# A change to a kernel

A Trainium2 kernel in raw Bass. Each change is traced through the code before it is run; then its result is given, and at the end why.

## The inputs

From the reference program:

~~~python
D_MODEL = 2048
BATCH = 1
SEQ = 256
DEPTH = 1
HEAD_DIM = 128
N_SB_HEADS = 8
N_DSA_HEADS = 8
N_IDX_HEADS = 16
IDX_DIM = 64
ROPE_THETA = 500000.0
ROPE_DIM = HEAD_DIM // 4
IDX_ROPE_DIM = IDX_DIM // 4
MAX_TOPK = 256
D_FF = 5632
CONV_WIDTH = 3
Q_BLOCK = 128
EPS = 1e-6
SB_W = N_SB_HEADS * HEAD_DIM
DSA_W = N_DSA_HEADS * HEAD_DIM
IDX_QW = N_IDX_HEADS * IDX_DIM
IN_SPLITS = (SB_W, SB_W, SB_W, DSA_W, DSA_W, DSA_W, IDX_QW, IDX_DIM, N_IDX_HEADS, D_MODEL, D_MODEL)
IN_COLS = sum(IN_SPLITS)
IN_OFFSETS = tuple(int(v) for v in np.cumsum(IN_SPLITS)[:-1])
kernel_name = "hybrid_stickbreak_dsa_convffn"
_drawn_inputs = setup_inputs
def setup_inputs(seed: int = 0) -> dict:
    key = jax.random.key(seed)
    ks = jax.random.split(key, 13)
    f32 = jnp.float32
    x = jax.random.normal(ks[0], (BATCH, SEQ, D_MODEL), f32)
    positions = jnp.broadcast_to(jnp.arange(SEQ, dtype=jnp.int32), (BATCH, SEQ))
    attn_norm_g = 1.0 + 0.02 * jax.random.normal(ks[1], (D_MODEL,), f32)
    w_in = jax.random.normal(ks[2], (D_MODEL, IN_COLS), f32) * D_MODEL ** -0.5
    q_norm_g = 1.0 + 0.02 * jax.random.normal(ks[3], (HEAD_DIM,), f32)
    k_norm_g = 1.0 + 0.02 * jax.random.normal(ks[4], (HEAD_DIM,), f32)
    w_branch = jax.random.normal(ks[5], (SB_W + DSA_W, D_MODEL), f32) * SB_W ** -0.5
    w_out = jax.random.normal(ks[6], (D_MODEL, D_MODEL), f32) * D_MODEL ** -0.5
    ffn_norm_g = 1.0 + 0.02 * jax.random.normal(ks[7], (D_MODEL,), f32)
    w_up = jax.random.normal(ks[8], (D_MODEL, 2 * D_FF), f32) * D_MODEL ** -0.5
    conv_w = jax.random.normal(ks[9], (CONV_WIDTH, 2 * D_FF), f32) * CONV_WIDTH ** -0.5
    conv_b = 0.01 * jax.random.normal(ks[10], (2 * D_FF,), f32)
    w_down = jax.random.normal(ks[11], (D_FF, D_MODEL), f32) * D_FF ** -0.5
    return {"x": x, "positions": positions, "attn_norm_g": attn_norm_g, "w_in": w_in,
            "q_norm_g": q_norm_g, "k_norm_g": k_norm_g, "w_branch": w_branch, "w_out": w_out,
            "ffn_norm_g": ffn_norm_g, "w_up": w_up, "conv_w": conv_w, "conv_b": conv_b,
            "w_down": w_down}
def setup_inputs(seed=0):
    import zlib
    import numpy as np
    out = dict(_drawn_inputs(seed))
    spreads = {}
    factors = {'attn_norm_g': 3.152, 'q_norm_g': 8.0, 'k_norm_g': 8.0, 'ffn_norm_g': 3.947, 'conv_b': 8.0}
    for name, (base, spread) in spreads.items():
        noise = np.random.default_rng([zlib.crc32(name.encode()), seed]).standard_normal(out[name].shape)
        drawn = base * np.exp(spread * noise) if base else spread * noise
        out[name] = __import__('jax').numpy.asarray(drawn.astype(out[name].dtype))
    for name, factor in factors.items():
        out[name] = (out[name] * factor).astype(out[name].dtype)
    return out
~~~

## The kernel

This version passes the check below. Parts that the changes do not touch are left out, as marked.

~~~python
import math
from collections import namedtuple
import numpy as np
import concourse.bass as bass
from concourse import mybir
from contextlib import ExitStack
def hybrid_layer(nc, x, positions, attn_norm_g, w_in, q_norm_g, k_norm_g, w_branch, w_out,
                 ffn_norm_g, w_up, conv_w, conv_b, w_down, out):
    f32 = mybir.dt.float32
    f32r = mybir.dt.float32r
    i32 = mybir.dt.int32
    ACT = mybir.ActivationFunctionType
    ALU = mybir.AluOpType
    AX = mybir.AxisListType
    ds = bass.ds
    P = 128
# ... lines 17 to 30 left out
    GRP = 512
# ... lines 32 to 34 left out
    SLOTS = 4
# ... lines 36 to 43 left out
    Step = namedtuple("Step", "m pair made chunk raw")
# ... lines 45 to 59 left out
    def block_steps(orders, chunk, raw):
        table = []
        for b, order in orders.items():
            for kind, pair in order:
                made = pair if kind == "summed" else None
                table.append(Step(b, pair, made, chunk, raw + 2 * len(table)))
# ... lines 66 to 75 left out
    ROW_RAWS = 2 * len(ROW_STEPS)
# ... lines 77 to 87 left out
    ROW_SLOT = [(q + SLOTS) % (SLOTS + 2) for q in range(ROW_RAWS)]
    ROW_SLOT += [q if q < SLOTS else q % SLOTS if q >= OUT_RAWS - SLOTS else q % (SLOTS + 2)
                 for q in range(OUT_RAWS)]
    def first_turn(q):
        if q < ROW_RAWS:
            return ROWS_AT[2] // SLOTS if ROW_SLOT[q] < SLOTS else 0
        return C_OUT // SLOTS - ROW_SAVED if ROW_SLOT[q] < SLOTS else ROW_LOADS
    ROW_TURN = [first_turn(q)
                + ROW_SLOT[ROW_RAWS if q >= ROW_RAWS else 0:q + 1].count(ROW_SLOT[q])
                for q in range(ROW_RAWS + OUT_RAWS)]
    ROW_BEFORE = [max([o for o in range(ROW_RAWS if q >= ROW_RAWS else 0, q)
                       if ROW_SLOT[o] == ROW_SLOT[q]], default=None)
# ... lines 100 to 103 left out
    S_BATCHES = 2 * S_PAIRS // 2
    NU = FF // GRP
    C_DOWN = C_UP + NU * 2 * CPG
    PAIRS = FT // 2
    Batch = namedtuple("Batch", "pair count whole_at diff_at rest_at hi_at lo_at")
    BATCHES = [Batch(8, 2, (1, 1), (2, 0), (2, 1), (3, 1), (4, 0)),
               Batch(10, 2, (5, 0), (5, 1), (6, 0), (6, 1), (7, 0)),
               Batch(12, 2, (9, 0), (10, 2), (12, 2), (13, 0), (14, 2)),
               Batch(0, 2, (19, 0), (19, 1), (20, 0), (21, 0), (21, 1)),
               Batch(2, 2, (25, 2), (27, 2), (29, 2), (30, 0), (31, 2))]
    SUMMED = [b.pair + j for b in BATCHES for j in range(b.count)]
    def down_steps():
        first = [(0, k, None) for k in range(8)]
        for i in range(6):
            first += [(0, SUMMED[i], i), (0, 14 + i, None)]
        first += [(0, k, None) for k in (20, 21)]
        rest = [k for k in range(PAIRS) if k not in SUMMED]
        second = [(1, rest[0], None)]
        for i in range(10):
            second += [(1, SUMMED[i], i), (1, rest[i + 1], None)]
        second += [(1, rest[11], None)]
        table, chunk = [], C_DOWN
        for i, (m, pair, made) in enumerate(first + second):
            table.append(Step(m, pair, made, chunk, 2 * i))
            chunk += 2 if made is None else 4
        assert all(sorted(s.pair for s in table if s.m == m) == [*range(PAIRS)] for m in range(2))
        return table, chunk
    STEPS, C_END = down_steps()
    WIDE_FROM = 20
    RAW_SLOT = [q % SLOTS if q < WIDE_FROM else (q - WIDE_FROM) % (SLOTS + 2)
                for q in range(2 * len(STEPS))]
    RAW_TURN = [(C_DOWN // SLOTS - ROW_SAVED - OUT_SAVED if RAW_SLOT[q] < SLOTS
                 else ROW_LOADS + OUT_EXTRA) + RAW_SLOT[:q + 1].count(RAW_SLOT[q])
                for q in range(2 * len(STEPS))]
    RAW_BEFORE = [max([o for o in range(q) if RAW_SLOT[o] == RAW_SLOT[q]], default=None)
                  for q in range(2 * len(STEPS))]
    S_LIST = [s for s in STEPS if s.made is not None]
    S_COUNT = {s: i for i, s in enumerate(S_LIST)}
    S_LAST = [[s for s in S_LIST if s.m == m][-1] for m in range(2)]
    P_END = [STEPS[PAIRS].chunk, C_END]
    ORDER = [["11p1", "12v5", "22v5", "u2", "u3", "11p2", "12v3", "21q4", "22e8", "12u2", "21u3",
              "22u3"],
             ["11p1", "12v5", "22v5", "u2", "u3", "12u2", "21u3", "22u3", "11p2", "12v3", "21q4",
              "22e8", "22f8"]]
    def summed(m, name):
        return len(ORDER[0]) * m + ORDER[m].index(name) + 1
    for first in (C_ROWS, C_HEADS, C_GATES, C_BRANCH, C_OUT, C_UP, C_DOWN):
        assert first % SLOTS == 0
    NONCAUSAL, TAKEN, MASKED = -1e38, -3e38, -1e30
    ROUND = 1.5 * 2.0 ** 23
    TWO_PI_A, TWO_PI_B = 6.28125, 0.00193500518798828125
    TWO_PI_C = 2 * math.pi - TWO_PI_A - TWO_PI_B
    SIN_MAX = 3.1415925
    FREQS = [float(np.float32(500000.0) ** np.float32(-i / HALF)) for i in range(HALF)]
    ctx = ExitStack()
    with ctx:
        KB = 1024
        ARENA = 206 * KB
        arena = ctx.enter_context(nc.sbuf_tensor("arena", [P, ARENA // 4], f32))
        base = nc.lookup_mloc(arena).addr
        def at(name, shape, offset, dtype=f32):
            assert offset + 4 * int(np.prod(shape)) <= ARENA
            return nc.alloc_sbuf_tensor_at(name, [P, *shape], dtype, offset=base + offset)
        def sem(name):
            return ctx.enter_context(nc.semaphore(name))
        hT = at("hT", [KT, 2 * S], 0, f32r)
        mT = at("mT", [KT, 2 * S], 0, f32r)
        tok = at("tok", [NB, TH, BLOCK], 32 * KB)
        gates = at("gates", [2 * KT, S], 72 * KB)
        diag = at("diag", [TH, P], 72 * KB)
        y = at("y", [TH, D], 88 * KB)
        ffT = at("ffT", [FT, 2 * S], 0, f32r)
# ... lines 176 to 182 stand in the diff
        params = at("params", [2 * KT + 4 * 2 * FT], 184 * KB + 512)
        A0 = 186 * KB
        neg_tri = at("neg_tri", [P], A0)
        neg_one = at("neg_one", [P], A0 + 512)
        qk_gain = at("qk_gain", [2, HD], A0 + 1024)
        tail = at("tail", [TH, TAIL], A0 + 2048)
        wix = at("wix", [TH, NI], A0 + 2688)
        cos_d = at("cos_d", [4, 2 * HALF], A0 + 2816)
        sin_d = at("sin_d", [4, 2 * HALF], A0 + 3328)
        cos_i = at("cos_i", [TH, 2 * IHALF], A0 + 3840)
        sin_i = at("sin_i", [TH, 2 * IHALF], A0 + 3968)
        bias = at("bias", [KEYS], A0 + 4096)
        scores = at("scores", [KEYS], A0 + 5632)
        probT = at("probT", [KEYS], A0 + 5632)
        W0 = A0 + 7 * KB
        part = [at(f"part{i}", [S], W0 + i * KB) for i in range(4)]
        sb_q = at("sb_q", [S], W0 + 4 * KB)
        sb_k = at("sb_k", [S], W0 + 5 * KB)
        ds_qk = at("ds_qk", [2 * S], W0 + 6 * KB)
        sb_v = at("sb_v", [TH, HD], W0 + 8 * KB)
        ds_v = at("ds_v", [TH, HD], W0 + 9 * KB)
        partb = [at(f"partb{i}", [S], W0 + (4 + i) * KB) for i in range(4)]
        rms_row = at("rms_row", [S], A0 + 17 * KB)
        one = at("one", [P], A0 + 18 * KB)
        Z0 = A0 + 19 * KB
        ss = at("ss", [TH, 4], Z0)
        var2 = at("var2", [TH], Z0 + 32)
        inv2 = at("inv2", [TH], Z0 + 64)
        warm = at("warm", [1], Z0 + 288)
        rstd2 = at("rstd2", [TH], Z0 + 96)
        top = at("top", [2], Z0 + 128)
        ntop = at("ntop", [2], Z0 + 160)
        psum_e = at("psum_e", [2], Z0 + 192)
        pinv = at("pinv", [2], Z0 + 224)
        sb_scale = at("sb_scale", [1], Z0 + 256)
        ikT = at("ikT", [S], 104 * KB, f32r)
        ikT_lo = at("ikT_lo", [S], 126 * KB, f32r)
        iqT_lo = at("iqT_lo", [2, S], 128 * KB, f32r)
        iq = at("iq", [TH, 4, ID], 106 * KB)
        iqT = at("iqT", [2, S], 108 * KB, f32r)
        relu = [at(f"relu{i}", [2, KEYS], (110 + 3 * i) * KB) for i in range(2)]
        rot_i = at("rot_i", [2, TH, 4, 2 * IHALF], 116 * KB)
        tailT = at("tailT", [S], 125 * KB)
        rows_in = at("rows_in", [6, P], 118 * KB)
        freq = at("freq", [HALF], 121 * KB)
        ang = at("ang", [2, TH, HALF], 121 * KB + 256)
        turn = at("turn", [2, TH, HALF], 121 * KB + 512)
        trig = at("trig", [2, TH, HALF], 121 * KB + 768)
        pos_i = at("pos_i", [TH], 122 * KB, i32)
        pos_f = at("pos_f", [TH], 122 * KB + 64)
        k_ix = at("k_ix", [TH, 2, ID], 123 * KB)
        rot_k = at("rot_k", [2, TH, 2, 2 * IHALF], 124 * KB)
        junk = at("junk", [TH, D], 32 * KB)
        left_s = [at("left_h", [S_PAIRS, 4, 2, P], 88 * KB, f32r),
                  at("left_m", [OUT_SUMMED, 4, 2, P], 48 * KB, f32r)]
        whole_s = [at("whole_h", [2, 2, S], 74 * KB), at("whole_m", [2, 2, S], 64 * KB)]
# ... lines 239 to 246 stand in the diff
                   for b in BLOCK_END}
        near_out = [at(f"near_out{o}", [GRP], (32 + 2 * o) * KB) for o in range(4)]
        sq = at("sq", [4, 2, HD], 72 * KB)
        qn = at("qn", [4, 2, HD], 76 * KB)
        rot_d = at("rot_d", [2, 4, 2, 2 * HALF], 80 * KB)
        ms = at("ms", [8], 82 * KB)
        inv = at("inv", [8], 82 * KB + 64)
        rstd = at("rstd", [8], 82 * KB + 128)
        best = at("best", [2, 8], 82 * KB + 192)
        soft = at("soft", [KEYS], 64 * KB)
        stay = at("stay", [KEYS], 64 * KB + 1536)
        stay_hi = at("stay_hi", [KEYS], 40 * KB, f32r)
        stay_lo = at("stay_lo", [KEYS], 40 * KB + 1536, f32r)
        neg_tri_r = at("neg_tri_r", [P], 43 * KB, f32r)
        neg_one_r = at("neg_one_r", [P], 43 * KB + 512, f32r)
        stick = at("stick", [KEYS], 64 * KB + 3072)
        logit = at("logit", [KEYS], 64 * KB + 4608)
        prob = at("prob", [KEYS], 64 * KB + 6144)
        sig = [[at(f"sig{b}{i}", [S], (32 + 4 * b + i) * KB) for i in range(4)] for b in range(2)]
        br = [[at(f"br{b}{i}", [S], (40 + 4 * b + i) * KB) for i in range(4)] for b in range(2)]
        junk2 = at("junk2", [TH, GRP], 40 * KB)
        U0 = A0
        u = [[at(f"u{b}{i}", [S + 2], U0 + (4 * b + i) * 1056) for i in range(4)]
             for b in range(2)]
# ... lines 271 to 278 stand in the diff
        leftb = [at(f"leftb{b}", [2, 3, 2, P], left_at[b], f32r) for b in range(len(BATCHES))]
        whole = [at(f"whole{b}", [2, 2, S], left_at[b]) for b in range(len(BATCHES))]
        left_raw = [at(f"left_raw{b}", [2, 4, P], (104, 108, 192, 192, 192)[b] * KB)
                    for b in range(len(BATCHES))]
        u2_sum = at("u2_sum", [GRP], 196 * KB)
        u3_sum = at("u3_sum", [GRP], 198 * KB)
        def ff_pairs(k, n):
            return ffT[:, 2 * k:2 * (k + n), :].rearrange("p (b k) (q s) -> p b k q s", b=n, q=2)
        banks = [ctx.enter_context(nc.psum_tensor(f"bank{i}", [P, 512], f32)) for i in range(8)]
        A, B = banks[:4], banks[4:]
        DIRECT, PARTIAL = (A, B), (B, A)
        NEAR = {2: B, 3: A, 4: B, 5: A, 6: B}
        FAR = {2: A, 3: B, 4: A, 5: B, 6: A}
        FAR_ORDER = (0, 1, 3, 2)
        SCORE_BANKS = ((B[1], B[2]), (B[3], B[0]))
        def stage(step):
            return int(step.m in OUT_BLOCKS)
        def left_pairs(i):
            src, k, n = (hT, mT)[i // 2], 2 * (i % 2), left_count(i)
            return src[:, 2 * k:2 * (k + n), :].rearrange("p (b k) (q s) -> p b k q s", b=n, q=2)
        def left_count(i):
            return min(2, (S_PAIRS, OUT_SUMMED)[i // 2] - 2 * (i % 2))
        w_landed = [sem(f"w_landed{i}") for i in range(SLOTS + 2)]
        hi_done = sem("hi_done")
        lo_done = sem("lo_done")
        hi_first = sem("hi_first")
        lo_first = sem("lo_first")
        w_used = sem("w_used")
        x_in = [sem(f"x_in{i}") for i in range(2 * TH)]
        pos_in = sem("pos_in")
        small_in = sem("small_in")
        conv_in = sem("conv_in")
        gain_in = sem("gain_in")
        x_again = sem("x_again")
        const_set = sem("const_set")
        const_sel = sem("const_sel")
        scale_set = sem("scale_set")
        rows_zero = sem("rows_zero")
        freq_set = sem("freq_set")
        warm_set = sem("warm_set")
        trig_step = sem("trig_step")
        angle_done = sem("angle_done")
        sin_done = sem("sin_done")
        cos_set = sem("cos_set")
        ss_done = sem("ss_done")
        var_done = sem("var_done")
        inv_done = sem("inv_done")
        rstd_done = sem("rstd_done")
        params_T = sem("params_T")
        params_done = sem("params_done")
        xT_full = sem("xT_full")
        xT_hi = sem("xT_hi")
        xT_lo = sem("xT_lo")
        tailT_half = sem("tailT_half")
        tailT_done = sem("tailT_done")
        tail_full = sem("tail_full")
        tok_full = sem("tok_full")
        tok_done = sem("tok_done")
        wix_done = sem("wix_done")
        row_joined = sem("row_joined")
        kix_a = sem("kix_a")
        kix_b = sem("kix_b")
        kix_done = sem("kix_done")
        kixT_full = sem("kixT_full")
        ikT_hi = sem("ikT_hi")
        iqT_hi = sem("iqT_hi")
        ikT_done = sem("ikT_done")
        score_zero = sem("score_zero")
        iq_rot = sem("iq_rot")
        iq_done = sem("iq_done")
        iqT_full = sem("iqT_full")
        iqT_done = sem("iqT_done")
        sc_full = sem("sc_full")
        relu_done = sem("relu_done")
        score_add = sem("score_add")
        score_masked = sem("score_masked")
        best_done = sem("best_done")
        taken_done = sem("taken_done")
        bias_raw = sem("bias_raw")
        bias_done = sem("bias_done")
        sq_done = sem("sq_done")
# ... lines 360 to 430 left out
        sum13_done = sem("sum13_done")
# ... lines 432 to 456 left out
        def _(sp):
            def load(slot, dst, src):
                sp.dma_start(dst, src).then_inc(w_landed[slot], 16)
            def load_group(c0, w, step, col, n=CPG, width=GRP, per=CK):
                for j in range(n):
                    wait_alone(sp, lo_done, c0 + j - AHEAD + step)
                    rows = w[j * per * P:(j + 1) * per * P, ds(col, width)]
                    load(j % SLOTS, raw[j % SLOTS][:, :].rearrange("p (k c) -> p k c", k=per),
                         rows.rearrange("(k p) c -> p k c", p=P))
            for half in range(2):
# ... lines 467 to 471 left out
                for c in range(C_ROWS // 2 * half, C_ROWS // 2 * (half + 1)):
                    rows = w_in[c * TAIL_CK * P:(c + 1) * TAIL_CK * P, TAIL_AT:TAIL_AT + TAIL]
                    load(c, raw[c][:, 0:TAIL_CK * TAIL].rearrange("p (k c) -> p k c", k=TAIL_CK),
# ... lines 475 to 479 left out
            def load_step(step, w, col):
                for k in range(2):
                    q = step.raw + k
                    slot, old = ROW_SLOT[q], ROW_BEFORE[q]
                    if old is not None:
                        was = (ROW_STEPS + OUT_STEPS)[old // 2]
                        wait_alone(sp, lo_done, was.chunk + old % 2 + 1)
                        if was.made is not None:
                            wait_alone(sp, (sum13_done, sum4_done)[old % 2],
                                       ROW_S.index(was) + 1)
                    elif slot < SLOTS:
                        wait_alone(sp, lo_done, (ROWS_AT[2], C_OUT)[stage(step)] - SLOTS + slot + 1)
                    elif stage(step):
                        wait_alone(sp, sig_done, 8 * 4)
                    kt = 2 * step.pair + k
                    load(slot, raw_s[stage(step)][slot][:, :],
# ... lines 496 to 509 left out
            for i, step in enumerate(STEPS):
                for k in range(2):
                    q = step.raw + k
# ... lines 513 to 517 left out
                    else:
                        was = STEPS[old // 2]
                        wait_alone(sp, lo_done, was.chunk + old % 2 + 1)
                        if was.made is not None:
                            wait_alone(sp, (sum13_done, sum4_done)[old % 2],
                                       len(ROW_S) + S_COUNT[was] + 1)
                    kt = 2 * step.pair + k
                    load(RAW_SLOT[q], raw_down[RAW_SLOT[q]][:, :],
# ... lines 526 to 539 left out
        def _(act):
            def split(c0, step=0, slots=1, width=2 * GRP):
# ... lines 542 to 547 left out
                act.activation(hi[s][:, 0:width], raw[s][:, 0:width], ACT.Copy)\
# ... lines 549 to 583 left out
            for k in range(CK):
                cols = slice(k * GRP, (k + 1) * GRP)
                act.activation(hi[0][:, cols], raw[0][:, cols], ACT.Copy)\
# ... lines 587 to 596 left out
            def chunk_hi(c):
# ... lines 598 to 601 left out
                if step.made is None or k < 2:
                    q = step.raw + k
                    src = raw_s[stage(step)][ROW_SLOT[q]]
                    act.wait_ge(w_landed[ROW_SLOT[q]], 16 * ROW_TURN[q])
                elif k == 2:
                    src = ssum13[stage(step)]
                    act.wait_ge(sum13_done, ROW_S.index(step) + 1)
                else:
                    src = ssum24[stage(step)]
# ... lines 611 to 877 left out
            def weights_in(q):
                act.wait_ge(w_landed[RAW_SLOT[q]], 16 * RAW_TURN[q])
                return raw_down[RAW_SLOT[q]]
# ... lines 881 to 891 left out
            def down_plain(i, step):
                for k in range(2):
                    if step.chunk + k >= C_DOWN + AHEAD:
                        down_hi(step.chunk + k, weights_in(step.raw + k))
                    between(i, k)
            def down_summed(i, step):
                down_hi(step.chunk, weights_in(step.raw), GRP)
                down_hi(step.chunk + 1, weights_in(step.raw + 1))
                act.wait_ge(sum13_done, len(ROW_S) + S_COUNT[step] + 1)
                down_hi(step.chunk + 2, sum13)
# ... lines 902 to 921 left out
        def _(dve):
            def split(c0, step=0, slots=1, width=2 * GRP):
                s = c0 % SLOTS
                dve.wait_ge(hi_done, c0 + 1 + SLOTS * slots * step)
                dve.tensor_tensor(lo[s][:, 0:width], raw[s][:, 0:width],
# ... lines 927 to 964 left out
                    then(dve.tensor_scalar(turn[:, q, :, :], ang[:, q, :, :], 1.0 / (2 * math.pi),
                                           0.25 * q, ALU.mult, ALU.add))
                then(dve.tensor_scalar(turn[:, :, :, :], turn[:, :, :, :], ROUND, None, ALU.add))
                then(dve.tensor_scalar(turn[:, :, :, :], turn[:, :, :, :], -ROUND, None, ALU.add))
                def flat(t):
                    return t[:, :, :, :].rearrange("p a b c -> p (a b c)")
                for piece in (TWO_PI_A, TWO_PI_B, TWO_PI_C):
                    then(dve.scalar_tensor_tensor(flat(ang), flat(turn), -piece, flat(ang),
                                                  ALU.mult, ALU.add))
                then(dve.tensor_scalar(ang[:, 1, :, :], ang[:, 1, :, :], math.pi / 2, None,
                                       ALU.add))
                dve.tensor_scalar(flat(ang), flat(ang), SIN_MAX, -SIN_MAX, ALU.min, ALU.max)\
                    .then_inc(angle_done, 1)
            dve.wait_ge(params_done, 1)
            for c in range(C_ROWS):
                if c == C_ROWS - 1:
                    split(c, width=TAIL_CK * TAIL)
                transposed_lo(hT, 0, 0, range(TAIL_CK * c, TAIL_CK * (c + 1)))
                if c < C_ROWS - 1:
                    split(c, width=TAIL_CK * TAIL)
            for k in range(CK):
                cols = slice(k * GRP, (k + 1) * GRP)
                if k == 0:
                    dve.wait_ge(hi_first, 1)
                else:
                    dve.wait_ge(hi_done, C_ROWS + 1)
                dve.tensor_tensor(lo[0][:, cols], raw[0][:, cols], hi[0][:, cols].bitcast(f32),
                                  ALU.subtract).then_inc(lo_first if k == 0 else lo_done, 1)
            for c in range(C_ROWS + 1, C_ROWS + AHEAD):
                split(c)
            dve.wait_ge(tailT_half, 1)
            dve.tensor_tensor(tailT[0:TAIL, :], A[2][0:TAIL, 0:S], tailT[0:TAIL, :], ALU.add)\
                .then_inc(tailT_done, 1)
            def tables():
                dve.wait_ge(sin_done, 1)
                for r in range(4):
                    for e in range(2):
                        dve.tensor_copy(cos_d[:, r, e * HALF:(e + 1) * HALF], trig[:, 1, r % 2, :])\
                            .then_inc(cos_set, 1)
                        dve.tensor_scalar(sin_d[:, r, e * HALF:(e + 1) * HALF],
                                          trig[:, 0, r % 2, :], (-1.0, 1.0)[e], None, ALU.mult)\
                            .then_inc(cos_set, 1)
                for e in range(2):
                    cols = slice(e * IHALF, (e + 1) * IHALF)
                    dve.tensor_copy(cos_i[:, :, cols], trig[:, 1, :, 0:HALF:2])\
                        .then_inc(cos_set, 1)
                    dve.tensor_scalar(sin_i[:, :, cols], trig[:, 0, :, 0:HALF:2],
                                      (-1.0, 1.0)[e], None, ALU.mult).then_inc(cos_set, 1)
            halves = ((0, 0, P), (1, P, KEYS))
            def chunk_lo(c):
                if c not in PART:
                    split(c)
                    return
                (step, k), s = PART[c], c % SLOTS
                if step.made is None or k < 2:
                    src = raw_s[stage(step)][ROW_SLOT[step.raw + k]]
                else:
                    src = (ssum13, ssum24)[k - 2][stage(step)]
                width = GRP if step.made is not None and k == 0 else 2 * GRP
                dve.wait_ge(hi_done, c + 1)
                dve.tensor_tensor(lo[s][:, 0:width], src[:, 0:width],
                                  hi[s][:, 0:width].bitcast(f32), ALU.subtract)\
                    .then_inc(lo_done, 1)
            def weight_sums(c):
                for n, step in enumerate(ROW_S):
                    first_at = step.chunk - (1 if stage(step) else 2)
                    second_at = step.chunk + (1 if stage(step) and step.made == 1
                                              else 0 if stage(step) else -1)
                    b1, b2 = [raw_s[stage(step)][ROW_SLOT[step.raw + k]] for k in range(2)]
                    s13, s24 = ssum13[stage(step)], ssum24[stage(step)]
                    if c == first_at:
                        for q in (step.raw, step.raw + 1):
                            dve.wait_ge(w_landed[ROW_SLOT[q]], 16 * ROW_TURN[q])
# ... lines 1038 to 1046 stand in the diff
                            dve.wait_ge(lo_done, ROW_S[n - 1].chunk + 4)
                        dve.tensor_tensor(s24[:, 0:GRP], s13[:, 0:GRP], b2[:, GRP:2 * GRP],
                                          ALU.add).then_inc(sum2_done, 1)
                        dve.wait_ge(sum2_done, n + 1)
                        dve.tensor_tensor(s24[:, GRP:2 * GRP], s24[:, 0:GRP], b2[:, 0:GRP],
                                          ALU.add).then_inc(sum4_done, 1)
            def sums_whole(i):
                a = left_pairs(i).bitcast(f32)
                if i < 2:
                    dve.wait_ge(xT_lo, KT)
                else:
                    dve.wait_ge(mT_done, 4 * (i - 1))
                dve.tensor_tensor(whole_s[i // 2][:, 0:left_count(i), :, :], a[:, :, :, 0, :],
                                  a[:, :, :, 1, :], ALU.add).then_inc(whole_done, 1)
            def sums_diff(i):
                f, d = [x_[i // 2][:, 0:left_count(i)] for x_ in (whole_s, left_sraw)]
                if i:
                    dve.wait_ge(left_done, i)
                dve.wait_ge(whole_done, i + 1)
                dve.tensor_tensor(d[:, :, 0, :], f[:, :, 0, P:S], f[:, :, 1, P:S], ALU.subtract)\
                    .then_inc(left1_raw, 1)
                dve.tensor_tensor(d[:, :, 2, :], f[:, :, 0, 0:P], f[:, :, 0, P:S], ALU.subtract)
            def sums_rest(i):
                f, d = [x_[i // 2][:, 0:left_count(i)] for x_ in (whole_s, left_sraw)]
                dve.wait_ge(left1_raw, i + 1)
                dve.tensor_tensor(d[:, :, 1, :], d[:, :, 0, :], f[:, :, 0, 0:P], ALU.subtract)\
                    .then_inc(left2_raw, 1)
                dve.wait_ge(left2_raw, i + 1)
                dve.tensor_tensor(d[:, :, 3, :], d[:, :, 1, :], f[:, :, 1, 0:P], ALU.add)\
                    .then_inc(left4_raw, 1)
            def sums_lo(i):
                at_, n = 2 * (i % 2), left_count(i)
                left = left_s[i // 2]
                dve.wait_ge(left_hi, i + 1)
                dve.tensor_tensor(left[:, at_:at_ + n, :, 1, :], left_sraw[i // 2][:, 0:n, :, :],
                                  left[:, at_:at_ + n, :, 0, :].bitcast(f32), ALU.subtract)\
                    .then_inc(left_done, 1)
            def first_block(i):
                if i == 0:
                    dve.wait_ge(const_sel, 2)
                    mean_squares(0, 2)
                if i == 2:
                    rms_diagonal(0)
                if i == 3:
                    angles()
                if i == 4:
                    dve.wait_ge(tok_done, TH)
                    dve.tensor_scalar(wix[:, :, :], tail[:, :, ID:TAIL], IDX_SCALE, None,
                                      ALU.mult).then_inc(wix_done, 1)
                if i == 6:
                    tables()
                if i == 7:
                    sums_whole(0)
                if i == 8:
                    sums_diff(0)
                if i == 9:
                    sums_rest(0)
                if i == 11:
                    sums_lo(0)
                if i == 12:
                    dve.wait_ge(ikT_hi, 1)
                    dve.tensor_tensor(ikT_lo[:, :], B[0][:, 0:S], ikT[:, :].bitcast(f32),
                                      ALU.subtract).then_inc(ikT_done, 1)
                if i == 12:
                    sums_whole(1)
                if i == 13:
                    sums_diff(1)
                if i == 14:
                    sums_rest(1)
            def index_block(i):
                for p, first in enumerate(INDEX_AT):
                    if i == first + 1:
                        dve.wait_ge(iqT_hi, p + 1)
# ... lines 1120 to 1356 left out
                    for o in ((0, 1), (2, 3))[c - OUT_AT[1] - 16]:
                        out_near(o)
                if c == C_UP + 1:
                    transposed_lo(h2T, KT, 1, range(4), A)
                if c == C_UP + 2:
                    dve.wait_ge(row_joined, ROW_JOINS + 20)
                    for o in range(4):
                        wait_full(dve, down_full, 4, 4, o, C_UP)
                        out_add(1, o, NEAR[NB + 1][o][:, :])
            dve.wait_ge(pad_zero, 8)
            def u_sum(b, n, ct):
                ready, full_at, done = ((part_done, 64, col_done), (bpart_done, 16, bcol_done))[b]
                dve.wait_ge(ready, full_at + 4 * n + ct + 1)
                dve.tensor_tensor(u[b][ct][:, 2:S + 2], (A, B)[b][ct][:, 0:S],
                                  u[b][ct][:, 2:S + 2], ALU.add).then_inc(done, 1)
            def neighbours(b, n, ct):
                e = 4 * n + ct
                w2, w1, w0 = ((gate_w2, gate_w1, gate_w0), (val_w2, val_w1, val_w0))[b]
                for k, before, done in ((1, w2, w1), (0, w1, w0)):
                    column = 2 * KT + 2 * FT * k + b * FT
                    dve.wait_ge(before, e + 1)
                    dve.scalar_tensor_tensor(conv[b][ct % 2][:, :], u[b][ct][:, k:k + S],
                                             params[:, ds(column + e, 1)], conv[b][ct % 2][:, :],
                                             ALU.mult, ALU.add).then_inc(done, 1)
            def ff_lo(n, ct):
                e = 4 * n + ct
                dve.wait_ge(ffT_hi, e + 1)
                dve.tensor_tensor(ffT[:, ds(e, 1), S:2 * S], conv[1][ct % 2][:, :].unsqueeze(1),
                                  ffT[:, ds(e, 1), 0:S].bitcast(f32), ALU.subtract)\
                    .then_inc(ffT_done, 1)
            def up_step(n, j):
                if j < 4:
                    u_sum(1, n - 1, j)
                at_ = (4, 6, 8, 10) if n is not NU else (4, 6, 8, 11)
                if j in at_:
                    ff_lo(n - 1, at_.index(j))
                at_ = (1, 3, 5, 7) if n is not NU else (1, 3, 5, 8)
                if j in at_:
                    neighbours(1, n - 1, at_.index(j))
            def gate_step(n, j):
                if j < 4:
                    u_sum(0, n, j)
                if j % 2:
                    neighbours(0, n, j // 2)
            def up_body(n, before):
                for j in range(2 * CPG):
                    if not before and 1 <= j < 7:
                        transposed_lo(h2T, KT, 1, [2 * j + 2, 2 * j + 3])
                    split(C_UP + AHEAD + j, n, 2 * CPG // SLOTS)
                    if before:
                        up_step(n, j)
                    elif j == 3:
                        mean_squares(1, 4)
                    elif j == 5:
                        rms_diagonal(1)
                    if j >= CPG:
                        gate_step(n, j - CPG)
            up_body(0, False)
            with dve.Fori(1, NU) as n:
                up_body(n, True)
            def down_lo(c, src, width=2 * GRP):
                s = c % SLOTS
                dve.wait_ge(hi_done, c + 1)
                dve.tensor_tensor(lo[s][:, 0:width], src[:, 0:width],
                                  hi[s][:, 0:width].bitcast(f32), ALU.subtract)\
                    .then_inc(lo_done, 1)
                up_step(NU, c - C_DOWN - AHEAD)
            def weights(q):
                return raw_down[RAW_SLOT[q]]
            def sums13(step):
                for q in (step.raw, step.raw + 1):
                    dve.wait_ge(w_landed[RAW_SLOT[q]], 16 * RAW_TURN[q])
                if S_COUNT[step]:
# ... lines 1430 to 1439 stand in the diff
                if n > 1:
                    dve.wait_ge(lo_done, S_LIST[n - 2].chunk + 4)
                else:
                    dve.wait_ge(left_done, S_BATCHES + 4)
                dve.tensor_tensor(sum24[:, 0:GRP], sum13[:, 0:GRP], b2[:, GRP:2 * GRP], ALU.add)\
                    .then_inc(sum2_done, 1)
                dve.wait_ge(sum2_done, len(ROW_S) + n)
                dve.tensor_tensor(sum24[:, GRP:2 * GRP], sum24[:, 0:GRP], b2[:, 0:GRP], ALU.add)\
                    .then_inc(sum4_done, 1)
            def left_whole(b, pair):
                a = ff_pairs(pair, 2).bitcast(f32)
                if b == 0:
                    dve.wait_ge(w_used, C_DOWN)
                if b == 4:
                    dve.wait_ge(ffT_done, FT)
                dve.tensor_tensor(whole[b][:, :, :, :], a[:, :, :, 0, :], a[:, :, :, 1, :],
                                  ALU.add).then_inc(whole_done, 1)
            def left_diff(b):
                f, d = whole[b], left_raw[b]
                if b == 2:
                    dve.wait_ge(ffT_done, FT)
                if b > 2:
                    dve.wait_ge(left_done, S_BATCHES + 2 * b)
                dve.wait_ge(whole_done, S_BATCHES + b + 1)
                dve.tensor_tensor(d[:, :, 0, :], f[:, :, 0, P:S], f[:, :, 1, P:S], ALU.subtract)                    .then_inc(left1_raw, 1)
                dve.tensor_tensor(d[:, :, 2, :], f[:, :, 0, 0:P], f[:, :, 0, P:S], ALU.subtract)
            def left_rest(b):
                f, d = whole[b], left_raw[b]
                dve.wait_ge(left1_raw, S_BATCHES + b + 1)
                dve.tensor_tensor(d[:, :, 1, :], d[:, :, 0, :], f[:, :, 0, 0:P], ALU.subtract)                    .then_inc(left2_raw, 1)
                dve.wait_ge(left2_raw, S_BATCHES + b + 1)
                dve.tensor_tensor(d[:, :, 3, :], d[:, :, 1, :], f[:, :, 1, 0:P], ALU.add)                    .then_inc(left4_raw, 1)
            def left_lo_part(b, pair):
                dve.wait_ge(left_hi, S_BATCHES + 2 * b + 2)
                dve.tensor_tensor(ff_pairs(pair, 2)[:, :, 0, 1, P:S], left_raw[b][:, :, 0, :],
                                  ff_pairs(pair, 2)[:, :, 0, 0, P:S].bitcast(f32), ALU.subtract)                    .then_inc(left_done, 1)
                dve.tensor_tensor(leftb[b][:, :, :, 1, :], left_raw[b][:, :, 1:4, :],
                                  leftb[b][:, :, :, 0, :].bitcast(f32), ALU.subtract)                    .then_inc(left_done, 1)
            def between(i, k):
                for b, batch in enumerate(BATCHES):
                    if batch.whole_at == (i, k):
                        left_whole(b, batch.pair)
                    if batch.diff_at == (i, k):
                        left_diff(b)
                    if batch.rest_at == (i, k):
                        left_rest(b)
                    if batch.lo_at == (i, k):
                        left_lo_part(b, batch.pair)
            def quarter(m, t, h):
                return y[:, t, m * BLOCK + h * GRP:m * BLOCK + (h + 1) * GRP]
            def add_to(m, t, h, term, op=ALU.add):
                cols = quarter(m, t, h)
                dve.tensor_tensor(cols, cols, term, op).then_inc(y_summed, 1)
            def add_p1(m):
                dve.wait_ge(far_copied, S_COPIES + m + 1)
                add_to(m, 0, 0, PARTIAL[m][0][:, :])
            def add_v5(m):
                dve.wait_ge(w_used, S_LAST[m].chunk + 3)
                add_to(m, 0, 1, PARTIAL[m][1][:, :])
                add_to(m, 1, 1, PARTIAL[m][1][:, :])
            def make_u2_u3(m):
                dve.wait_ge(w_used, S_LAST[m].chunk + 4)
                dve.tensor_tensor(u2_sum[:, :], PARTIAL[m][2][:, :], u2_sum[:, :], ALU.add)\
                    .then_inc(y_summed, 1)
                dve.wait_ge(y_summed, summed(m, "u2"))
                dve.tensor_tensor(u3_sum[:, :], PARTIAL[m][3][:, :], u2_sum[:, :], ALU.add)\
                    .then_inc(y_summed, 1)
            def sub_u2(m):
                dve.wait_ge(y_summed, summed(m, "12v3" if m == 0 else "12v5"))
                add_to(m, 0, 1, u2_sum[:, :], ALU.subtract)
            def add_u3(m):
                dve.wait_ge(y_summed, summed(m, "21q4" if m == 0 else "u3"))
# ... lines 1512 to 1532 left out
            def down_plain(i, step, after):
                for k in range(2):
                    if step.chunk + k >= C_DOWN + AHEAD:
                        down_lo(step.chunk + k, weights(step.raw + k))
# ... lines 1537 to 1540 left out
            def down_summed(i, step):
                down_lo(step.chunk, weights(step.raw), GRP)
                down_lo(step.chunk + 1, weights(step.raw + 1))
                down_lo(step.chunk + 2, sum13)
# ... lines 1545 to 1763 left out
        def _(pe):
            def mm(o, l, r, start, stop):
                return pe.matmul(o, l, r, start=start, stop=stop, skip_group_check=True)
            def rows_chunk(c, slot, src, kts, width, outs, first, last, free, full):
                n = len(kts)
                wh = hi[slot][:, 0:n * width].rearrange("p (k c) -> p k c", k=n)
                wl = lo[slot][:, 0:n * width].rearrange("p (k c) -> p k c", k=n)
# ... lines 1771 to 1789 left out
            def cols_chunk(c, slot, src, kts, bank, first, last, free, full):
                wh = hi[slot][:, :].rearrange("p (k c) -> p k c", k=CK)
                wl = lo[slot][:, :].rearrange("p (k c) -> p k c", k=CK)
# ... lines 1793 to 1944 left out
            def src_part(step, kt, t):
                src = (hT, mT)[stage(step)]
                return src[:, kt, t * P:(t + 1) * P], src[:, kt, S + t * P:S + (t + 1) * P]
            def rows_plain(step, last):
                for k in range(2):
# ... lines 1950 to 1952 left out
                    if stage(step):
# ... lines 1954 to 1965 left out
            def rows_summed(step, end):
                b, c, k = step.m, step.chunk, step.pair
                near, far = NEAR[b], FAR[b]
                left = left_s[stage(step)]
# ... lines 1970 to 1975 left out
                pe.wait_ge(left_done, 2 * stage(step) + step.made // 2 + 1)
# ... lines 1977 to 2179 left out
~~~

## The check

Each version is built for the chip and then run in the instruction-level simulator with its race detector on. The run must end, and the outputs must be finite and agree with the reference within bounds. A version can fail by a data race, a semaphore race, a deadlock, NaN or inf, wrong values, a read of memory that it has not written, or a refusal by the build. The simulator fills memory that was never written with NaN and refuses most reads of bytes that still belong to an earlier tile.

## Change 1, to the kernel above

~~~diff
--- before.py
+++ after.py
@@ -176,7 +176,8 @@
         qkT = at("qkT", [2 * NH, 2 * S], 104 * KB)
         oT = at("oT", [2 * NH, 2 * S], 104 * KB, f32r)
         h2T = at("h2T", [KT, 2 * S], 104 * KB, f32r)
-        raw = [at(f"raw{i}", [2 * GRP], (136 + 4 * i) * KB) for i in range(SLOTS)]
+        raw_two = [at(f"raw{i}", [2, 2 * GRP], (136 + 4 * i) * KB) for i in range(0, SLOTS, 2)]
+        raw = [raw_two[i // 2][:, i % 2, :] for i in range(SLOTS)]
         hi = [at(f"hi{i}", [2 * GRP], (152 + 4 * i) * KB, f32r) for i in range(SLOTS)]
         lo = [at(f"lo{i}", [2 * GRP], (168 + 4 * i) * KB, f32r) for i in range(SLOTS)]
         ident = at("ident", [P], 184 * KB)
@@ -239,8 +240,9 @@
         left_sraw = [at("left_hraw", [2, 4, P], 78 * KB), at("left_mraw", [2, 4, P], 68 * KB)]
         ssum13 = [at("hsum13", [2 * GRP], 74 * KB), at("msum13", [2 * GRP], 64 * KB)]
         ssum24 = [at("hsum24", [2 * GRP], 78 * KB), at("msum24", [2 * GRP], 68 * KB)]
+        raw45m = at("raw45m", [2, 2 * GRP], 72 * KB)
         raw_s = [raw + [at("raw4h", [2 * GRP], 82 * KB), at("raw5h", [2 * GRP], 199 * KB)],
-                 raw + [at("raw4m", [2 * GRP], 72 * KB), at("raw5m", [2 * GRP], 76 * KB)]]
+                 raw + [raw45m[:, 0, :], raw45m[:, 1, :]]]
         FAR_AT = {2: (86, 193, 195, 197), 3: (86, 193, 195, 197), 4: (88, 90, 92, 94),
                   5: (80, 82, 84, 86), 6: (80, 82, 84, 86)}
         far_out = {b: [at(f"far_out{b}{i}", [GRP], at_ * KB) for i, at_ in enumerate(FAR_AT[b])]
@@ -271,8 +273,8 @@
         conv = [[at(f"conv{b}{i}", [S], U0 + 9 * KB + (2 * b + i) * KB) for i in range(2)]
                 for b in range(2)]
         silu = [at(f"silu{i}", [S], U0 + (13 + i) * KB) for i in range(4)]
-        raw_down = raw + [at(f"raw{i}", [2 * GRP], (168 + 4 * i) * KB)
-                          for i in range(SLOTS, SLOTS + 2)]
+        raw45 = at("raw45", [2, 2 * GRP], 184 * KB)
+        raw_down = raw + [raw45[:, 0, :], raw45[:, 1, :]]
         sum13 = at("sum13", [2 * GRP], 104 * KB)
         sum24 = at("sum24", [2 * GRP], 108 * KB)
         left_at = [112 * KB, 118 * KB, 124 * KB, 130 * KB, 200 * KB]
@@ -1038,9 +1040,18 @@
                         if n:
                             dve.wait_ge(lo_done, ROW_S[n - 1].chunk + 3)
                         dve.wait_ge(left_done, 2 * stage(step) + 2)
-                        dve.tensor_tensor(s13[:, 0:GRP], b1[:, 0:GRP], b1[:, GRP:2 * GRP], ALU.add)
-                        dve.tensor_tensor(s13[:, GRP:2 * GRP], b1[:, GRP:2 * GRP],
-                                          b2[:, GRP:2 * GRP], ALU.add).then_inc(sum13_done, 1)
+                        slot = ROW_SLOT[step.raw]
+                        if slot < SLOTS or stage(step):
+                            both = (raw_two + [raw45m])[slot // 2]
+                            dve.tensor_tensor(s13[:, :].rearrange("p (n c) -> p n c", n=2),
+                                              b1[:, :].rearrange("p (n c) -> p n c", n=2),
+                                              both[:, :, GRP:2 * GRP], ALU.add)\
+                                .then_inc(sum13_done, 1)
+                        else:
+                            dve.tensor_tensor(s13[:, 0:GRP], b1[:, 0:GRP], b1[:, GRP:2 * GRP],
+                                              ALU.add)
+                            dve.tensor_tensor(s13[:, GRP:2 * GRP], b1[:, GRP:2 * GRP],
+                                              b2[:, GRP:2 * GRP], ALU.add).then_inc(sum13_done, 1)
                     if c == second_at:
                         dve.wait_ge(sum13_done, n + 1)
                         if n:
@@ -1430,10 +1441,11 @@
                     dve.wait_ge(lo_done, S_LIST[S_COUNT[step] - 1].chunk + 3)
                 else:
                     dve.wait_ge(left_done, S_BATCHES + 2)
-                b1, b2 = weights(step.raw), weights(step.raw + 1)
-                dve.tensor_tensor(sum13[:, 0:GRP], b1[:, 0:GRP], b1[:, GRP:2 * GRP], ALU.add)
-                dve.tensor_tensor(sum13[:, GRP:2 * GRP], b1[:, GRP:2 * GRP], b2[:, GRP:2 * GRP],
-                                  ALU.add).then_inc(sum13_done, 1)
+                b1 = weights(step.raw)
+                both = (raw_two + [raw45])[RAW_SLOT[step.raw] // 2]
+                dve.tensor_tensor(sum13[:, :].rearrange("p (n c) -> p n c", n=2),
+                                  b1[:, :].rearrange("p (n c) -> p n c", n=2),
+                                  both[:, :, GRP:2 * GRP], ALU.add).then_inc(sum13_done, 1)
             def sums24(step):
                 n, b2 = S_COUNT[step] + 1, weights(step.raw + 1)
                 dve.wait_ge(sum13_done, len(ROW_S) + n)
~~~

### Trace

1. The hunks, in order.
- H1: `raw0..raw3` become two tensors `raw_two[0]`, `raw_two[1]` of shape `[P, 2, 1024]` at 136 and 144 KB; `raw[i]` becomes the view `raw_two[i // 2][:, i % 2, :]`.
- H2: `raw4m`, `raw5m` become views of `raw45m`, `[P, 2, 1024]`, at 72 KB; the stage 0 extras `raw4h`, `raw5h` stay separate.
- H3: the two extra `raw_down` slots become views of `raw45` at 184 KB.
- H4: in `weight_sums`, two adds into `s13` become one 3-D add where `slot < SLOTS or stage(step)`; touches `ROW_SLOT`, `raw_two`, `raw45m`, `sum13_done`.
- H5: in `sums13`, the same fusion without a fallback; touches `RAW_SLOT`, `raw_two`, `raw45`, `sum13`, `sum13_done`.

2. Bytes of H1. Each tensor holds 2 × 1024 × 4 = 8 KB per partition. `raw_two[0]` covers 136–144 KB, with views at 136 and 140. `raw_two[1]` has i = 2, so 136 + 8 = 144, covering 144–152 KB, with views at 144 and 148. The old offsets `(136 + 4 * i)` gave 136, 140, 144, 148, and `hi0` starts at 152. Names `raw0` and `raw2` are unique. No byte moves.

3. Bytes of H2 and H3. `raw45m` covers 72–80 KB with views at 72 and 76, the old `raw4m` and `raw5m` offsets. The old down extras sat at 168 + 16 = 184 and 168 + 20 = 188 KB; `raw45` covers 184–192 KB with the same two views. The assert in `at` holds, 192 KB against 206 KB. Both tensors overlap others (`gates`, `whole_h`, `ident`, `params`), by exactly the bytes the old pairs overlapped, and each access still touches one 4 KB view or the two second halves.

4. Uses of the views. The printed uses index again, such as `raw[s][:, 0:width]`, `raw[j % SLOTS][:, :].rearrange("p (k c) -> p k c", k=per)`, `raw[0][:, cols]`, `raw_s[...][slot][:, :]`, `raw_down[RAW_SLOT[q]][:, :]`. Each, `raw4h` and `raw5h` apart, slices a `[128, 1024]` pattern with partition step 2048 elements, one row of the new tensor, in dim 0. The Trainium skill, SBUF — State Buffer, states that partitions come from dim 0 stepping one row and that later dims step within the partition, running past the row if they reach that far. Slot 1's view ends at element 2047, inside the row. Some uses in lines 611–877 are left out.

5. What the fused add computes. Output `s13[:, n, c]`, first input `b1[:, n, c]`, second input `both[:, n, 512 + c]`, all `[128, 2, 512]` fp32. For n = 0 this is `b1[0:512] + both[0][512:1024]`; for n = 1 it is `b1[512:1024] + both[1][512:1024]`. The old lines were `b1[0:GRP] + b1[GRP:]` and `b1[GRP:] + b2[GRP:]`. They agree only if `both[:, 0]` is b1 and `both[:, 1]` is b2. Is the slot of `step.raw` always even, with `step.raw + 1` in the next slot?

6. Down steps, H5. `Step(m, pair, made, chunk, 2 * i)` makes raw even. For q < 20 the slot is q % 4; for q ≥ 20 it is (q − 20) % 6. The summed steps of `first` are i = 8, 10, 12, 14, 16, 18:
- i = 8: q = 16, 17, slots 0, 1, `raw_two[0]`.
- i = 10: q = 20, 21, slots 0, 1.
- i = 12: q = 24, 25, slots 4, 5, index 2, `raw45`.
- i = 14: q = 28, 29, slots 2, 3, `raw_two[1]`.
`first` has 8 + 12 + 2 = 22 steps, so `second` sums at i = 23, 25, … 41. At i = 23, q = 46 gives 26 % 6 = 2; at the last, i = 41, q = 82 gives 62 % 6 = 2, slots 2, 3. Moduli 4 and 6 and offset 20 are all even, so an even q always lands on an even slot and q + 1 follows it. The index stays in 0..2 of a three-entry list.

7. Row steps, stage 0, H4. `raw + 2 * len(table)` keeps the parity of the block's base, which is set in the left-out lines 66–75. The passing loader uses `(ROW_STEPS + OUT_STEPS)[old // 2]` and `old % 2` to recover step and half, which fixes step i at raw 2i. The slot (q + 4) % 6 runs 4, 5, 0, 1, 2, 3 for q = 0..5. Pairs on 0/1 and 2/3 take `raw_two`. A pair on 4/5 has `slot < SLOTS` false and `stage(step)` 0, so it goes to the `else` branch with the old lines, as needed for `raw4h` at 82 KB and `raw5h` at 199 KB.

8. Out steps, stage 1. `ROW_RAWS = 2 * len(ROW_STEPS)` is even, so the local q is even for a step's first raw. The rule is q for q < 4, q % 4 for q ≥ `OUT_RAWS` − 4, otherwise q % 6. Could a pair straddle the switch at `OUT_RAWS` − 4? `OUT_RAWS` is defined in left-out lines; the loader draws two raws per step through `q = step.raw + k`, so the count over whole steps is even and the switch falls between pairs. Slots 4/5 select `raw45m`, whose views are `raw_s[1][4]` and `raw_s[1][5]`. The pairing holds in all three ranges.

9. Waits before the read. The fused add reads b1 whole and the second half of b2, the same bytes as the two old adds. Both landings are waited on in unchanged lines: `for q in (step.raw, step.raw + 1): dve.wait_ge(w_landed[...], 16 * ..._TURN[q])`. Each slot keeps its own `w_landed` semaphore. The write of `s13` and `sum13` stays behind the `lo_done … chunk + 3` and `left_done` waits. No wait was removed by the diff.

10. Increments and reuse. Each branch increments `sum13_done` once per summed step, so `ROW_S.index(step) + 1` and `len(ROW_S) + n` keep their meaning. In the fused branches the increment now sits on the instruction that writes both halves, so there the readers `sums24`, `chunk_hi` and `down_hi(step.chunk + 2, sum13)` are covered directly. Can a refill overtake the read of b2? For an even `old` the loader waits on `sum13_done`. For an odd `old` it waits on `sum4_done`, whose add follows `dve.wait_ge(sum13_done, ...)` and `sum2_done`, so the fused add has completed first.

11. Does the strided read reach bytes in flight? `both[:, :, 512:1024]` spans elements 512–2047 of the row; the gap 1024–1535 is the first half of b2, written by the DMA already waited on. DMAs into the other slot of a tensor write disjoint elements, at addresses that did not change. Every byte read was written under the new name by `load`, which uses the same views.

12. Legality on the vector engine. Both inputs and the output are SBUF fp32, start at partition 0 and have two free dims with steps of 512 or 1024 elements. The Trainium skill, VectorE: DVE Perf Modes, ties the hang and the build refusal to two SBUF inputs that start at different partitions; here they start together. The output does not overlap the inputs.

13. Weighing. Addresses are unchanged, the pairing of slots holds in all three tables, counts are kept, and the fp32 sums are the same. The riskiest new access is `both[:, :, GRP:2 * GRP]`, closed by the even slot rules in `RAW_SLOT` and `ROW_SLOT` and by the two `w_landed` waits. The forecast is a pass.

Verdict before the run: it passes the check (chance of passing: 88 in 100).

### Result

The version passed the check. It also gave the right result on a Trainium2 chip.

## Why change 1 passed

A near version read memory that it had not written, or went out of bounds:

~~~text
RuntimeError: Attempt to read data for sbuf tensor arena (id: 6) accessed memory that's potentially conflicting with
  - raw4h_139 (line 166, 
~~~

From that version to this one (the hunks that bear on the fault; 2 others are left out):

~~~diff
--- before.py
+++ after.py
@@ -177,5 +177,6 @@
         oT = at("oT", [2 * NH, 2 * S], 104 * KB, f32r)
         h2T = at("h2T", [KT, 2 * S], 104 * KB, f32r)
-        raw = [at(f"raw{i}", [2 * GRP], (136 + 4 * i) * KB) for i in range(SLOTS)]
+        raw_two = [at(f"raw{i}", [2, 2 * GRP], (136 + 4 * i) * KB) for i in range(0, SLOTS, 2)]
+        raw = [raw_two[i // 2][:, i % 2, :] for i in range(SLOTS)]
         hi = [at(f"hi{i}", [2 * GRP], (152 + 4 * i) * KB, f32r) for i in range(SLOTS)]
         lo = [at(f"lo{i}", [2 * GRP], (168 + 4 * i) * KB, f32r) for i in range(SLOTS)]
@@ -240,8 +241,7 @@
         ssum13 = [at("hsum13", [2 * GRP], 74 * KB), at("msum13", [2 * GRP], 64 * KB)]
         ssum24 = [at("hsum24", [2 * GRP], 78 * KB), at("msum24", [2 * GRP], 68 * KB)]
-        RAW_KB = [[136, 140, 144, 148, 82, 199], [136, 140, 144, 148, 72, 76],
-                  [136, 140, 144, 148, 184, 188]]
+        raw45m = at("raw45m", [2, 2 * GRP], 72 * KB)
         raw_s = [raw + [at("raw4h", [2 * GRP], 82 * KB), at("raw5h", [2 * GRP], 199 * KB)],
-                 raw + [at("raw4m", [2 * GRP], 72 * KB), at("raw5m", [2 * GRP], 76 * KB)]]
+                 raw + [raw45m[:, 0, :], raw45m[:, 1, :]]]
         FAR_AT = {2: (86, 193, 195, 197), 3: (86, 193, 195, 197), 4: (88, 90, 92, 94),
                   5: (80, 82, 84, 86), 6: (80, 82, 84, 86)}
@@ -285,7 +285,4 @@
         u2_sum = at("u2_sum", [GRP], 196 * KB)
         u3_sum = at("u3_sum", [GRP], 198 * KB)
-        def right_halves(where, slot1, slot2):
-            at1, at2 = RAW_KB[where][slot1] * 256, RAW_KB[where][slot2] * 256
-            return bass.AP(arena, at1 + GRP, [[ARENA // 4, P], [at2 - at1, 2], [1, GRP]])
         def ff_pairs(k, n):
             return ffT[:, 2 * k:2 * (k + n), :].rearrange("p (b k) (q s) -> p b k q s", b=n, q=2)
@@ -1044,9 +1041,16 @@
                             dve.wait_ge(lo_done, ROW_S[n - 1].chunk + 3)
                         dve.wait_ge(left_done, 2 * stage(step) + 2)
-                        dve.tensor_tensor(s13[:, :].rearrange("p (n c) -> p n c", n=2),
-                                          b1[:, :].rearrange("p (n c) -> p n c", n=2),
-                                          right_halves(stage(step), ROW_SLOT[step.raw],
-                                                       ROW_SLOT[step.raw + 1]), ALU.add)\
-                            .then_inc(sum13_done, 1)
+                        slot = ROW_SLOT[step.raw]
+                        if slot < SLOTS or stage(step):
+                            both = (raw_two + [raw45m])[slot // 2]
+                            dve.tensor_tensor(s13[:, :].rearrange("p (n c) -> p n c", n=2),
+                                              b1[:, :].rearrange("p (n c) -> p n c", n=2),
+                                              both[:, :, GRP:2 * GRP], ALU.add)\
+                                .then_inc(sum13_done, 1)
+                        else:
+                            dve.tensor_tensor(s13[:, 0:GRP], b1[:, 0:GRP], b1[:, GRP:2 * GRP],
+                                              ALU.add)
+                            dve.tensor_tensor(s13[:, GRP:2 * GRP], b1[:, GRP:2 * GRP],
+                                              b2[:, GRP:2 * GRP], ALU.add).then_inc(sum13_done, 1)
                     if c == second_at:
                         dve.wait_ge(sum13_done, n + 1)
~~~

The fragile place is the second input of the fused add, `both[:, :, GRP:2 * GRP]`. It must hold the right halves of b1 and b2, read under the name that `load` wrote. The views `raw_two[i // 2][:, i % 2, :]`, `raw45m[:, 0, :]` and `raw45[:, 0, :]` give writer and reader one tensor, at the old addresses. Even raws land on even slots in `RAW_SLOT` and `ROW_SLOT`, so `slot // 2` selects the pair. `raw4h` at 82 KB and `raw5h` at 199 KB share no tensor, and `if slot < SLOTS or stage(step)` keeps the two separate adds for them.

The near version read the same halves through `right_halves`, a `bass.AP(arena, ...)`. The message names `arena` as the tensor read and `raw4h` as the conflict, likely the stage 0 read at `RAW_KB` entries 82 and 199. The rule comes from the check and the message: the simulator refuses most reads under one tensor's name of bytes that belong to another. The passing kernel reads those bytes as `b1` and `b2`, their own names.

The offsets in `right_halves` address the intended bytes behind the same `w_landed` waits, so that fault is likely the simulator's alone; no chip run of the near version is shown.

The trace in hindsight. Step 12 is loose in wording: the skill page ties the hang to inputs that start in different quadrants, and only the build refusal to different start partitions; both inputs here start at partition 0, so its conclusion stands. Steps 5 to 8 decided the values: the slots recount as given (q = 24 gives slot 4, q = 46 and q = 82 give slot 2). Steps 7 and 11 closed the risk that the near version met, through the `else` branch and the loads under the new names. Step 4 rested on the printed uses of the views and could not see the left-out ones. Steps 7 and 8 inferred the even raw base and an even `OUT_RAWS` from the loader, since their definitions are left out. The pass and the right chip result settle these doubts.

To carry over. When two adds over neighbouring buffers are fused into one strided read, check that the read goes through the tensor name that the loads write, not an enclosing arena. Check also that every slot pair lies in one tensor, in order.
